# A change to a kernel

A Trainium2 kernel in Tile for eight cores. Each change is traced through the code before it is run; then its result is given, and at the end why.

## The inputs

From the reference program:

~~~python
D_MODEL = 1024
BATCH = 1
SEQ = 256
DEPTH = 2
N_MIXERS = 2
HEAD_DIM = 64
N_HEADS = D_MODEL // HEAD_DIM
MIX_WIDTH = N_HEADS * HEAD_DIM
N_KV_A = max(1, N_HEADS // 8)
N_KV_B = max(1, N_HEADS // 4)
WINDOW = 128
MOBA_BLOCK = 256
MOBA_TOPK = 3
MOBA_Q_CHUNK = 16
ROPE_THETA = 10000.0
NORM_EPS = 1e-5
NEG = -1e30
N_LAYERS_A = (DEPTH + 1) // 2
N_LAYERS_B = DEPTH // 2
IN_A = 2 * MIX_WIDTH + 2 * N_KV_A * HEAD_DIM
IN_B = 2 * MIX_WIDTH + 2 * N_KV_B * HEAD_DIM
kernel_name = "hybrid_swa_sink_moba_gated"
_drawn_inputs = setup_float32
def setup_float32(seed: int = 0) -> dict:
    key = jax.random.key(0)
    ks = jax.random.split(key, 7)
    x = jax.random.normal(ks[0], (BATCH, SEQ, D_MODEL), jnp.float32)
    norm_g = 1.0 + 0.02 * jax.random.normal(ks[1], (DEPTH, D_MODEL), jnp.float32)
    w_in_a = jax.random.normal(ks[2], (N_LAYERS_A, D_MODEL, IN_A), jnp.float32) * D_MODEL ** -0.5
    sinks_a = jax.random.normal(ks[3], (N_LAYERS_A, N_HEADS), jnp.float32)
    w_in_b = jax.random.normal(ks[4], (N_LAYERS_B, D_MODEL, IN_B), jnp.float32) * D_MODEL ** -0.5
    w_out = jax.random.normal(ks[5], (DEPTH, MIX_WIDTH, D_MODEL), jnp.float32) * MIX_WIDTH ** -0.5
    final_g = 1.0 + 0.02 * jax.random.normal(ks[6], (D_MODEL,), jnp.float32)
    return {"x": x, "norm_g": norm_g, "w_in_a": w_in_a, "sinks_a": sinks_a,
            "w_in_b": w_in_b, "w_out": w_out, "final_g": final_g}
def setup_float32(seed=0):
    import zlib
    import numpy as np
    out = dict(_drawn_inputs(seed))
    spreads = {}
    factors = {'norm_g': 8.0, 'sinks_a': 3.151, 'final_g': 2.729}
    for name, (base, spread) in spreads.items():
        noise = np.random.default_rng([zlib.crc32(name.encode()), seed]).standard_normal(out[name].shape)
        drawn = base * np.exp(spread * noise) if base else spread * noise
        out[name] = __import__('jax').numpy.asarray(drawn.astype(out[name].dtype))
    for name, factor in factors.items():
        out[name] = (out[name] * factor).astype(out[name].dtype)
    return out
def setup_inputs():
    return {k: jnp.asarray(v).astype(jnp.bfloat16) for k, v in setup_float32(0).items()}
~~~

## The kernel

This version passes the check below. Lines that stand in the diff are not repeated here, as marked.

~~~python
# ... lines 1 to 5 stand in the diff
AX = mybir.AxisListType
BF = mybir.dt.bfloat16
F32 = mybir.dt.float32
F32R = mybir.dt.float32r
FP16 = mybir.dt.float16
ENG = mybir.EngineType
NEG = -1e30
GROUP = [list(range(8))]
# ... lines 14 to 60 stand in the diff
        tc.manual_schedule(engines={ENG.PE, ENG.Activation, ENG.DVE, ENG.SP}),
    ):
        def T(shape, name, dt=BF):
# ... lines 64 to 312 stand in the diff
~~~

## The check

Each version is built for the chip and then run in the instruction-level simulator with its race detector on. The run must end, and the outputs must be finite and agree with the reference within bounds. A version can fail by a data race, a semaphore race, a deadlock, NaN or inf, wrong values, a read of memory that it has not written, or a refusal by the build. The simulator fills memory that was never written with NaN and refuses most reads of bytes that still belong to an earlier tile. Tile gives a tile its slot at its first write; tiles of one tag take their slots in the order in which the code first writes them, while other ready work may be reordered; a deadlock over slots is found when the kernel is built. The race detector takes semaphore waits and drains, with what follows from them, as order. Queue order serves between TensorE's matmuls and transposes, except in the row-tile case below; on another engine it does not order a compute instruction's write after an earlier compute instruction's read, whatever the distance. It also counts as data races, when nothing orders them, two engines on one PSUM bank and 32-partition quadrant, reads included; two matmuls from different row tiles of one tiling mode into one bank and quadrant; and two Pool instructions in which different Q7 cores both read or both write the same 16 partitions, the cores being counted from each operand's start partition. A wait on an engine's compute instruction covers its earlier compute instructions. Most reads of SBUF or PSUM bytes last written under another tensor's name are refused, padding included.

## Change 1, to the kernel above

~~~diff
--- before.py
+++ after.py
@@ -1,5 +1,4 @@
 import numpy as np
-import ml_dtypes
 from concourse import mybir, bass
 ACT = mybir.ActivationFunctionType
 ALU = mybir.AluOpType
@@ -14,47 +13,18 @@
 def input_shard_spec():
     c = ("core_a", "core_b", "hbm")
     return {"w_out": (None, None, c), "sinks_a": (None, c), "final_g": (c,)}
-def _consts():
-    bf = ml_dtypes.bfloat16
-    i = np.arange(128)
-    ident = np.eye(128, dtype=np.float32)
-    causal = np.where(i[None, :] > i[:, None], NEG, 0.0)
-    swa = np.where(i[None, :] <= i[:, None], NEG, 0.0)
-    rot = np.zeros((64, 64), np.float32)
-    for j in range(32):
-        rot[j + 32, j] = -1.0
-        rot[j, j + 32] = 1.0
-    pq = np.zeros((128, 128), np.float32)
-    pq[:64, :64] = rot
-    pq[64:, 64:] = rot
-    ik = np.zeros((128, 128), np.float32)
-    ik[:64, :64] = np.eye(64)
-    ik[:64, 64:] = np.eye(64)
-    pk = np.zeros((128, 128), np.float32)
-    pk[:64, :64] = rot
-    pk[:64, 64:] = rot
-    sel = np.zeros((128, 64), np.float32)
-    sel[64:, :] = np.eye(64)
-    ones = np.ones((128, 128), np.float32)
-    pack = np.concatenate([ident, -ident, causal, swa, ones, sel], axis=1)
-    rpack = np.concatenate([ident, pq, ik, pk, ones / 32], axis=1)
+def _tables():
     pos = np.arange(256, dtype=np.float32)
     inv = np.float32(10000.0) ** (-np.arange(0, 64, 2, dtype=np.float32) / np.float32(64))
     ang = (pos[:, None] * inv[None, :]).astype(np.float32)
     cos, sin = np.cos(ang).T, np.sin(ang).T
-    tab = np.concatenate([np.tile(cos, (4, 1)), np.tile(sin, (4, 1))], axis=1)
-    return pack.astype(bf), rpack.astype(bf), tab.astype(np.float32)
+    return np.concatenate([np.tile(cos, (4, 1)), np.concatenate([sin, -sin, sin, -sin])], axis=1).astype(np.float32)
 def kernel(tc, ins, outs):
     nc = tc.nc
     x, norm_g, w_a, sinks, w_b, w_out, fg = (
         ins[k] for k in ("x", "norm_g", "w_in_a", "sinks_a", "w_in_b", "w_out", "final_g"))
     out = outs[0]
-    c_pack, c_rpack, c_tab = _consts()
-    d_rp = nc.inline_tensor(c_rpack, name="c_rpack")
-    d_pack = nc.inline_tensor(c_pack, name="c_pack")
-    d_tab = nc.inline_tensor(c_tab, name="c_tab")
-    pid_sp = nc.sync.partition_id()
-    pid_act = nc.scalar.partition_id()
+    d_tab = nc.inline_tensor(_tables(), name="c_tab")
     with (
         tc.sbuf_pool(name="sb", bufs=1) as sb,
         tc.psum_pool(name="ps", bufs=1) as ps,
@@ -64,249 +34,383 @@
             return sb.tile(shape, dt, name=name)
         def P(shape, name, tag, dt=F32):
             return ps.tile(shape, dt, name=name, tag=tag)
-        nc.scalar.preload_act_table_set("natural_log_exp_and_others")
-        eps = T([128, 1], "eps", F32)
-        nc.vector.memset(eps[:], 1e-5)
-        def rstd(o, i, name):
-            ln = T(list(i.shape), f"ln_{name}", F32)
-            nc.scalar.activation(out=ln[:], in_=i, func=ACT.Ln, bias=eps[:i.shape[0]])
-            nc.scalar.activation(out=o, in_=ln[:], func=ACT.Exp, scale=-0.5)
-        x_sb = T([128, 2, 1024], "x_sb")
+        def mm(o, a, b, start=False, stop=False):
+            nc.tensor.matmul(o, a, b, start=start, stop=stop, skip_group_check=True)
+        x_sb = [T([128, 1024], f"x_sb{i}") for i in range(2)]
+        nc.sync.dma_start(out=x_sb[0][:], in_=x[0, 0:128, :])
+        nc.scalar.dma_start(out=x_sb[1][:], in_=x[0, 128:256, :])
+        g_rows = T([8, 128], "g_rows")
+        nc.scalar.dma_start(out=g_rows[:], in_=norm_g[0].rearrange("(k p) -> k p", p=128))
+        pid = nc.sync.partition_id()
+        nc.scalar.preload_act_table_set("exp_and_others")
+        wq, wkv, wz = {}, {}, {}
+        offs = {"a": (w_a, 1024, 1152, 1280, 4), "b": (w_b, 1024, 1280, 1536, 2)}
+        for l in "ab":
+            for d, n in ((wq, "q"), (wkv, "kv"), (wz, "z")):
+                d[l] = T([128, 8, 128], f"w{n}_{l}")
+        def load_w(l, which):
+            w, k0, v0, z0, grp = offs[l]
+            r = w[0].rearrange("(k p) c -> p k c", p=128)
+            for n in which:
+                t, c0, c = {"q": (wq[l][:], pid * 128, 128), "k": (wkv[l][:, :, 0:64], (pid // grp) * 64 + k0, 64),
+                            "v": (wkv[l][:, :, 64:128], (pid // grp) * 64 + v0, 64), "z": (wz[l][:], pid * 128 + z0, 128)}[n]
+                nc.sync.dma_start(out=t, in_=r[:, :, bass.ds(c0, c)])
+        load_w("a", "qkv")
+        tab = T([128, 2, 256], "tab", F32)
+        nc.sync.dma_start(out=tab[:], in_=d_tab[:, :].rearrange("p (a t) -> p a t", a=2))
+        sk = T([128, 2], "sk")
+        nc.scalar.dma_start(out=sk[:], in_=sinks[0:1, :].broadcast_to([128, 2]))
+        load_w("a", "z")
+        xs = T([128, 2, 128], "xs")
+        nc.sync.dma_start(out=xs[:], in_=x[0].rearrange("(n p) d -> p n d", p=128)[:, :, bass.ds(pid * 128, 128)])
+        g1 = T([128, 1], "g1")
+        nc.sync.dma_start(out=g1[:], in_=norm_g[1, bass.ds(pid * 128, 128)].rearrange("(p o) -> p o", o=1))
+        wo = [T([128, 8, 128], f"wo{i}") for i in range(2)]
+        nc.sync.dma_start(out=wo[0][:], in_=w_out[0].rearrange("(k p) c -> p k c", p=128))
+        load_w("b", "qkvz")
+        nc.sync.dma_start(out=wo[1][:], in_=w_out[1].rearrange("(k p) c -> p k c", p=128))
+        fgb = T([128, 128], "fgb")
+        nc.sync.dma_start(out=fgb[:], in_=fg[:].rearrange("(o c) -> o c", o=1).broadcast_to([128, 128]))
         ident = T([128, 128], "ident")
-        xr = x[0].rearrange("(n p) d -> p n d", p=128)
-        nc.sync.dma_start(out=x_sb[:, 0, :], in_=xr[:, 0, :])
-        nc.scalar.dma_start(out=ident[:], in_=d_pack[:, 0:128])
-        nc.scalar.dma_start(out=x_sb[:, 1, :], in_=xr[:, 1, :])
-        g0 = T([128, 8], "g0")
-        nc.scalar.dma_start(out=g0[:], in_=norm_g[0].rearrange("(k p) -> p k", p=128))
-        wq, wkv, wz = {}, {}, {}
-        offs = {"a": (128, 1024, 1152, 1280, 4), "b": (128, 1024, 1280, 1536, 2)}
-        def load_w(l, w, e, pid):
-            _, k0, v0, z0, grp = offs[l]
-            wq[l] = T([128, 8, 128], f"wq_{l}")
-            wkv[l] = T([128, 8, 128], f"wkv_{l}")
-            wz[l] = T([128, 8, 128], f"wz_{l}")
-            r = w[0].rearrange("(k p) c -> p k c", p=128)
-            e.dma_start(out=wq[l][:], in_=r[:, :, bass.ds(pid * 128, 128)])
-            e.dma_start(out=wkv[l][:, :, 0:64], in_=r[:, :, bass.ds((pid // grp) * 64 + k0, 64)])
-            e.dma_start(out=wkv[l][:, :, 64:128], in_=r[:, :, bass.ds((pid // grp) * 64 + v0, 64)])
-            e.dma_start(out=wz[l][:], in_=r[:, :, bass.ds(pid * 128 + z0, 128)])
-        load_w("a", w_a, nc.sync, pid_sp)
-        tab = T([128, 2, 256], "tab", F32)
-        nc.scalar.dma_start(out=tab[:], in_=d_tab[:, :].rearrange("p (a t) -> p a t", a=2))
-        rp = T([128, 5, 128], "rp", F32R)
-        rpb = T([128, 5, 128], "rpb")
-        nc.scalar.dma_start(out=rpb[:], in_=d_rp[:, :].rearrange("p (a t) -> p a t", a=5))
-        nc.gpsimd.tensor_copy(rp[:], rpb[:])
-        idr, pq, ik, pk, o32 = (rp[:, i, :] for i in range(5))
-        pack = T([128, 576], "pack")
-        nc.scalar.dma_start(out=pack[:], in_=d_pack[:, 128:704])
-        negid, causal, swa, ones = (pack[:, 128 * i:128 * i + 128] for i in range(4))
-        sel = pack[:, 512:576]
-        sk = T([128, 2], "sk")
-        nc.gpsimd.dma_start(out=sk[:], in_=sinks[0:1, :].broadcast_to([128, 2]))
-        wo = T([128, 2, 8, 128], "wo")
-        xs = T([128, 2, 128], "xs")
-        nc.sync.dma_start(out=xs[:], in_=xr[:, :, bass.ds(pid_sp * 128, 128)])
-        g1 = T([128, 1], "g1")
-        nc.sync.dma_start(out=g1[:], in_=norm_g[1, bass.ds(pid_sp * 128, 128)].rearrange("(p o) -> p o", o=1))
-        nc.sync.dma_start(out=wo[:, 0], in_=w_out[0].rearrange("(k p) c -> p k c", p=128))
-        load_w("b", w_b, nc.sync, pid_sp)
-        nc.sync.dma_start(out=wo[:, 1], in_=w_out[1].rearrange("(k p) c -> p k c", p=128))
-        fgb = T([128, 128], "fgb")
-        nc.gpsimd.dma_start(out=fgb[:], in_=fg[:].rearrange("(o c) -> o c", o=1).broadcast_to([128, 128]))
+        causal = T([128, 128], "causal")
+        swa = T([128, 128], "swa")
+        pat = dict(base=0, pattern=[[-1, 128]], channel_multiplier=1)
+        nc.gpsimd.memset(ident[:], 0.0)
+        nc.gpsimd.affine_select(out=ident[:], in_=ident[:], compare_op=ALU.not_equal, fill=1.0, **pat)
+        nc.gpsimd.memset(causal[:], 0.0)
+        nc.gpsimd.affine_select(out=causal[:], in_=causal[:], compare_op=ALU.is_ge, fill=NEG, **pat)
+        nc.gpsimd.memset(swa[:], NEG)
+        nc.gpsimd.affine_select(out=swa[:], in_=swa[:], compare_op=ALU.is_ge, fill=0.0, **pat)
+        half = T([128, 2], "half", F32)
+        nc.vector.memset(half[:], -0.5)
+        ones = T([128, 1], "ones")
+        nc.vector.memset(ones[:], 1.0)
+        idr = T([128, 128], "idr", F32R)
+        swp = T([128, 128], "swp", F32R)
+        negid = T([128, 128], "negid")
+        nc.vector.tensor_copy(idr[:], ident[:])
+        v4 = lambda t: t[:].rearrange("p (h b c) -> p h b c", h=2, b=2)
+        for b in range(2):
+            nc.vector.tensor_copy(v4(swp)[:, :, b, :], v4(ident)[:, :, 1 - b, :])
+        idk = T([64, 2, 64], "idk", F32R)
+        swk = T([64, 2, 64], "swk", F32R)
+        for t, w in ((idk, idr), (swk, swp)):
+            nc.vector.tensor_copy(t[:], w[0:64, 0:64].unsqueeze(1).broadcast_to([64, 2, 64]))
+        nc.vector.tensor_scalar(out=negid[:], in0=ident[:], scalar1=-1.0, scalar2=None, op0=ALU.mult)
+        def rstd(o, i):
+            nc.vector.tensor_scalar(out=i, in0=i, scalar1=1e-5, scalar2=None, op0=ALU.add)
+            nc.gpsimd.tensor_tensor(out=o, in0=i, in1=half[:, 0:i.shape[1]], op=ALU.pow)
         junk = T([128, 1024], "junk")
         ssx = T([128, 2], "ssx", F32)
         rs = T([128, 2], "rs", F32)
-        rs_hi = T([128, 2], "rs_hi")
-        rs_lo = T([128, 2], "rs_lo")
+        rs_h = T([128, 2, 2], "rs_h", F32R)
         xT = T([128, 8, 256], "xT", F32R)
+        g0 = T([128, 8], "g0")
+        p_g = P([128, 8], "p_g", "F", BF)
+        px = [P([128, 8, 128], f"px{tt}", "RZ"[tt], BF) for tt in range(2)]
+        nc.tensor.transpose(p_g[:], g_rows[:], ident[0:8, 0:8])
         for tt in range(2):
-            px = P([128, 8, 128], f"px{tt}", f"A{tt}", BF)
             for k in range(8):
-                nc.tensor.transpose(px[:, k, :], x_sb[:, tt, 128 * k:128 * k + 128], ident[:])
-            nc.vector.tensor_tensor(out=xT[:, :, 128 * tt:128 * tt + 128], in0=px[:],
+                nc.tensor.transpose(px[tt][:, k, :], x_sb[tt][:, 128 * k:128 * k + 128], ident[:])
+            nc.scalar.activation(out=junk[:], in_=x_sb[tt][:], func=ACT.Square, scale=1.0 / 32,
+                                 accum_out=ssx[:, tt:tt + 1])
+        nc.vector.tensor_copy(g0[:], p_g[:])
+        for tt in range(2):
+            nc.vector.tensor_tensor(out=xT[:, :, 128 * tt:128 * tt + 128], in0=px[tt][:],
                                     in1=g0[:].unsqueeze(2).broadcast_to([128, 8, 128]), op=ALU.mult)
-            nc.scalar.activation(out=junk[:], in_=x_sb[:, tt, :], func=ACT.Square, scale=1.0 / 32,
-                                 accum_out=ssx[:, tt:tt + 1])
-        rstd(rs[:], ssx[:], "x")
-        nc.vector.tensor_copy(rs_hi[:], rs[:])
-        nc.vector.tensor_tensor(out=rs_lo[:], in0=rs[:], in1=rs_hi[:], op=ALU.subtract)
-        p_rs = P([128, 256], "p_rs", "B0")
-        for tt in range(2):
-            for i, r in enumerate((rs_hi, rs_lo)):
-                nc.tensor.matmul(p_rs[:, 128 * tt:128 * tt + 128], r[:, tt:tt + 1].broadcast_to([128, 128]), ident[:],
-                                 start=(i == 0), stop=(i == 1))
-        rsb = T([128, 256], "rsb", F32)
-        nc.vector.tensor_copy(rsb[:], p_rs[:])
-        wr = {}
-        for n, w, e in (("q", wq["a"], nc.scalar), ("kv", wkv["a"], nc.vector), ("z", wz["a"], nc.scalar)):
-            wr[n] = T([128, 8, 128], f"wr_{n}", F32R)
-            (e.copy if e is nc.scalar else e.tensor_copy)(wr[n][:], w[:])
-        wq["a"], wkv["a"], wz["a"] = wr["q"], wr["kv"], wr["z"]
-        def layer(l, hT, rsb):
-            tabr = T([128, 2, 256], f"tabr_{l}", F32)
+        sk8 = T([128, 2], "sk8")
+        nc.vector.tensor_scalar(out=sk8[:], in0=sk[:], scalar1=8.0, scalar2=None, op0=ALU.mult)
+        rstd(rs[:], ssx[:])
+        nc.vector.tensor_copy(rs_h[:, 0], rs[:])
+        nc.vector.tensor_tensor(out=rs_h[:, 1], in0=rs[:], in1=rs_h[:, 0], op=ALU.subtract)
+        def masks(l):
+            s = P([128, 2, 512], f"p_s_{l}", "S")
+            t = P([128, 2, 512], f"p_t_{l}", "T")
+            for h in range(2):
+                mm(s[:, h, 0:128], ident[:], causal[:], start=True)
+                mm(s[:, h, 258:386], ident[:], causal[:])
+                if l == "a":
+                    mm(s[:, h, 130:258], ident[:], swa[:])
+                    mm(s[:, h, 128:129], ident[:], sk8[:, h:h + 1])
+                    mm(s[:, h, 386:387], ident[:], sk8[:, h:h + 1])
+                mm(t[:, h, 0:128], causal[:], ident[:], start=True)
+                mm(t[:, h, 256:384], causal[:], ident[:])
+                if l == "a":
+                    mm(t[:, h, 128:256], swa[:], ident[:])
+            return s, t
+        class Layer:
+            def __init__(self, l):
+                self.l = l
+                self.S, self.T = masks(l)
+                self.qk = P([128, 2, 256], f"p_qk_{l}", "A0")
+                self.t12 = [T([128, 2, 2, 128], f"t12_{l}{tt}", F32R) for tt in range(2)]
+                self.vt = T([128, 256], f"vt_{l}", FP16)
+                self.qks = [T([128, 2, 128], f"qk_{l}{tt}", F32R) for tt in range(2)]
+                self.v = [T([128, 64], f"v_{l}{tt}", FP16) for tt in range(2)]
+                self.zs = T([128, 256], f"zs_{l}", F32)
+                self.gz = T([128, 256], f"gz_{l}", F32)
+                self.m = [T([128, 2], f"m_{l}{tt}") for tt in range(2)]
+                self.og = [T([128, 128], f"og_{l}{tt}", FP16) for tt in range(2)]
+            def cols(self, tt):
+                return slice(128 * tt, 128 * tt + 128)
+            def t_mul(self, tt, tab):
+                c = self.cols(tt)
+                for j in range(2):
+                    nc.vector.tensor_tensor(out=self.t12[tt][:, j], in0=self.qk[:, :, c],
+                                            in1=tab[:, j:j + 1, c].broadcast_to([128, 2, 128]), op=ALU.mult)
+            def v_mul(self, tt, rsb):
+                c = self.cols(tt)
+                nc.vector.tensor_tensor(out=self.vt[64:128, c], in0=self.qk[64:128, 1, c], in1=rsb[64:128],
+                                        op=ALU.mult)
+            def rope(self, tt):
+                if tt == 0:
+                    self.r = P([128, 2, 256], f"p_r_{self.l}", "R")
+                r, t = self.r, self.t12[tt]
+                c = self.cols(tt)
+                mm(r[:, 0, c], idr[:], t[:, 0, 0], start=(tt == 0))
+                mm(r[:, 0, c], swp[:], t[:, 1, 0])
+                for j, w in enumerate((idk, swk)):
+                    mm(r[:, 1, c], w[:].rearrange("p a b -> p (a b)"), t[0:64, j, 1],
+                       stop=(j == 1))
+            def v_tr(self, tt):
+                mm(self.S[:, tt, 400:464], self.vt[64:128, self.cols(tt)], ident[64:128, 64:128], stop=True)
+            def v_ev(self, tt):
+                nc.scalar.copy(self.v[tt][:], self.S[:, tt, 400:464])
+            def scores(self, tt):
+                for h in range(2):
+                    d = slice(64 * h, 64 * h + 64)
+                    q = self.qks[tt][d, 0, :]
+                    if tt == 0:
+                        mm(self.S[:, h, 0:128], q, self.qks[0][d, 1, :], stop=True)
+                    else:
+                        for b in range(2):
+                            mm(self.S[:, h, 130 + 128 * b:258 + 128 * b], q, self.qks[b][d, 1, :], stop=True)
+                for h in range(2):
+                    d = slice(64 * h, 64 * h + 64)
+                    q = self.qks[tt][d, 0, :]
+                    for b in range(tt + 1):
+                        mm(self.T[:, h, 128 * (tt + b):128 * (tt + b) + 128], self.qks[b][d, 1, :], q)
+            def max(self, tt):
+                n = 128 * (tt + 1) + (self.l == "a")
+                c = 130 * tt
+                nc.vector.tensor_reduce(out=self.m[tt][:], in_=self.S[:, :, c:c + n], axis=AX.X, op=ALU.max)
+            def sub_max(self, tt):
+                for h in range(2):
+                    w = self.m[tt][:, h:h + 1].broadcast_to([128, 128])
+                    if tt == 0:
+                        mm(self.T[:, h, 0:128], w, negid[:], stop=True)
+                    else:
+                        mm(self.T[:, h, 128:384], w, negid[:].unsqueeze(1).broadcast_to([128, 2, 128]), stop=True)
+            def sink_exp(self, tt):
+                e = T([128, 2], f"e{tt}", F32)
+                self.e = T([128, 2], f"eb{tt}")
+                nc.vector.tensor_tensor(out=e[:], in0=sk8[:], in1=self.m[tt][:], op=ALU.subtract)
+                nc.scalar.activation(out=self.e[:], in_=e[:], func=ACT.Exp, scale=0.125)
+            def exp(self, tt):
+                self.p = T([128, 2, 128 * (tt + 1)], f"pT_{self.l}{tt}")
+                nc.scalar.activation(out=self.p[:], in_=self.T[:, :, 128 * tt:128 * (2 * tt + 1)], func=ACT.Exp,
+                                     scale=0.125)
+            def z_ev(self, rsb):
+                for t, r in rsb:
+                    nc.vector.scalar_tensor_tensor(out=self.zs[:, t], in0=self.z[:, t], scalar=0.5, in1=r,
+                                                   op0=ALU.mult, op1=ALU.mult)
+                th = T([128, 256], f"th_{self.l}", F32)
+                nc.scalar.activation(out=th[:], in_=self.zs[:], func=ACT.Tanh)
+                nc.vector.scalar_tensor_tensor(out=self.gz[:], in0=th[:], scalar=1.0, in1=self.zs[:], op0=ALU.add,
+                                               op1=ALU.mult)
+            def pv(self, tt):
+                if tt == 0:
+                    self.o = P([128, 512], f"p_o_{self.l}", "Z")
+                p, o = self.p, self.o
+                den = self.S[:, 0, 480 + 2 * tt:482 + 2 * tt]
+                if self.l == "a":
+                    mm(den, ident[:], self.e[:])
+                for h in range(2):
+                    for b in range(tt + 1):
+                        mm(den[:, h:h + 1], p[:, h, 128 * b:128 * b + 128], ones[:], stop=(b == tt))
+                rf = T([128, 2], f"rf_{self.l}{tt}", FP16)
+                with nc.allow_low_precision("1/den is in (0, 1]; og is fp16 too"):
+                    nc.vector.reciprocal(rf[:], den)
+                for h in range(2):
+                    d = slice(64 * h, 64 * h + 64)
+                    for b in range(tt + 1):
+                        mm(o[d, self.cols(tt)], self.v[b][:], p[:, h, 128 * b:128 * b + 128],
+                           start=(b == 0 and tt == 0), stop=(b == tt))
+                u = T([128, 128], f"u_{self.l}{tt}", F32)
+                nc.vector.tensor_tensor(out=u[:], in0=o[:, self.cols(tt)], in1=self.gz[:, self.cols(tt)], op=ALU.mult)
+                c = slice(256 + 128 * tt, 384 + 128 * tt)
+                for h in range(2):
+                    mm(o[64 * h:64 * h + 64, c], rf[:, h:h + 1].broadcast_to([128, 64]), ident[:], stop=True)
+                nc.vector.tensor_tensor(out=self.og[tt][:], in0=u[:], in1=o[:, c], op=ALU.mult)
+        oa = [T([128, 8, 128], f"oa{i}", FP16) for i in range(2)]
+        ha = [T([128, 8, 128], f"ha{i}", FP16) for i in range(2)]
+        sa = [T([128, 8, 1], f"sa{i}", F32) for i in range(2)]
+        ob = [T([128, 8, 128], f"ob{i}", FP16) for i in range(2)]
+        fa = [T([128, 8, 130], f"fa{i}") for i in range(2)]
+        with tc.collective(replica_groups=GROUP, shared_outs=[t[:] for g in (oa, ha, sa, ob, fa) for t in g],
+                           sems=10) as cc:
+            sems = iter(cc.sems)
+            def send(dst, src):
+                s = next(sems)
+                i = cc.remote_dma_broadcast_einops(dst, src, remote_sem=s, repeat="R p f -> S p R f")
+                return lambda: cc.wait_inc(s, i, acquire=[dst])
+            A = Layer("a")
+            p_rs = P([128, 256], "p_rs", "F")
+            for tt in range(2):
+                for i in range(2):
+                    mm(p_rs[:, 128 * tt:128 * tt + 128], rs_h[:, i, tt:tt + 1].broadcast_to([128, 128]), idr[:],
+                       start=(i == 0 and tt == 0), stop=(i == 1))
+            wr = {n: T([128, 8, 128], f"wr_{n}", F32R) for n in ("q", "kv", "z")}
+            nc.scalar.copy(wr["q"][:, 0:4], wq["a"][:, 0:4])
+            nc.scalar.copy(wr["q"][:, 4:8], wq["a"][:, 4:8])
+            rsb = T([128, 256], "rsb", F32)
+            nc.scalar.copy(rsb[:], p_rs[:])
+            nc.vector.tensor_copy(wr["kv"][:, :, 0:64], wkv["a"][:, :, 0:64])
+            nc.vector.tensor_copy(wr["kv"][:, :, 64:128], wkv["a"][:, :, 64:128])
+            tabr = T([128, 2, 256], "tabr", F32)
             nc.vector.tensor_tensor(out=tabr[:], in0=tab[:], in1=rsb[:].unsqueeze(1).broadcast_to([128, 2, 256]),
                                     op=ALU.mult)
-            p_qk = P([128, 2, 256], f"p_qk_{l}", "A0")
-            for i, w in enumerate((wq[l], wkv[l])):
+            for i, n in enumerate(("q", "kv")):
                 for k in range(8):
-                    nc.tensor.matmul(p_qk[:, i, :], w[:, k, :], hT[:, k, :], start=(k == 0), stop=(k == 7))
-            p_z = P([128, 256], f"p_z_{l}", "A1")
+                    mm(A.qk[:, i, :], wr[n][:, k, :], xT[:, k, :], start=(k == 0 and i == 0), stop=(k == 7))
+            A.t_mul(0, tabr)
+            A.v_mul(0, rsb[:, 0:128])
+            A.rope(0)
+            A.v_tr(0)
+            nc.scalar.copy(A.qks[0][:], A.r[:, :, 0:128])
+            A.t_mul(1, tabr)
+            A.v_mul(1, rsb[:, 128:256])
+            nc.scalar.copy(wr["z"][:, 0:4], wz["a"][:, 0:4])
+            nc.vector.tensor_copy(wr["z"][:, 4:8], wz["a"][:, 4:8])
+            A.scores(0)
+            A.rope(1)
+            A.v_tr(1)
+            nc.scalar.copy(A.qks[1][:], A.r[:, :, 128:256])
+            A.max(0)
+            A.sub_max(0)
+            A.sink_exp(0)
+            A.exp(0)
+            A.v_ev(0)
+            A.scores(1)
+            A.z = P([128, 256], "p_z_a", "A0")
             for k in range(8):
-                nc.tensor.matmul(p_z[:], wz[l][:, k, :], hT[:, k, :], start=(k == 0), stop=(k == 7))
-            t12 = T([128, 2, 2, 256], f"t12_{l}", F32R)
-            for j in range(2):
-                nc.vector.tensor_tensor(out=t12[:, j], in0=p_qk[:],
-                                        in1=tabr[:, j:j + 1, :].broadcast_to([128, 2, 256]), op=ALU.mult)
-            vt = T([128, 256], f"vt_{l}", FP16)
-            nc.vector.tensor_tensor(out=vt[64:128], in0=p_qk[64:128, 1, :], in1=rsb[64:128], op=ALU.mult)
-            zs = T([128, 256], f"zs_{l}", F32)
-            nc.vector.tensor_tensor(out=zs[:], in0=p_z[:], in1=rsb[:], op=ALU.mult)
-            p_s = P([128, 2, 512], f"p_s_{l}", "S")
-            p_t = P([128, 2, 512], f"p_t_{l}", "ST")
-            sink = l == "a"
-            for h in range(2):
-                mm = lambda o, a, b, **kw: nc.tensor.matmul(o, a, b, skip_group_check=True, **kw)
-                mm(p_s[:, h, 0:128], ident[:], causal, start=True, stop=False)
-                mm(p_s[:, h, 258:386], ident[:], causal, start=False, stop=False)
-                if sink:
-                    mm(p_s[:, h, 130:258], ident[:], swa, start=False, stop=False)
-                    mm(p_s[:, h, 128:129], ident[:], sk8[:, h:h + 1], start=False, stop=False)
-                    mm(p_s[:, h, 386:387], ident[:], sk8[:, h:h + 1], start=False, stop=False)
-                mm(p_t[:, h, 0:128], causal, ident[:], start=True, stop=False)
-                mm(p_t[:, h, 256:384], causal, ident[:], start=False, stop=False)
-                if sink:
-                    mm(p_t[:, h, 128:256], swa, ident[:], start=False, stop=False)
-            p_r = P([128, 2, 256], f"p_r_{l}", "A0")
-            for i, (a, b) in enumerate(((idr, pq), (ik, pk))):
-                nc.tensor.matmul(p_r[:, i, :], a, t12[:, 0, i, :], start=True, stop=False)
-                nc.tensor.matmul(p_r[:, i, :], b, t12[:, 1, i, :], start=False, stop=True)
-            p_v = P([128, 2, 64], f"p_v_{l}", "B0")
-            for st in range(2):
-                nc.tensor.matmul(p_v[:, st, :], vt[64:128, 128 * st:128 * st + 128], sel[64:128], start=True, stop=True)
-            qk = T([128, 2, 256], f"qk_{l}", F32R)
-            nc.scalar.copy(qk[:], p_r[:])
-            v_sb = T([128, 2, 64], f"v_{l}", FP16)
-            nc.vector.tensor_copy(v_sb[:], p_v[:])
-            for h in range(2):
-                d = slice(64 * h, 64 * h + 64)
-                mm(p_s[:, h, 0:128], qk[d, 0, 0:128], qk[d, 1, 0:128], start=False, stop=False)
-                mm(p_s[:, h, 130:386], qk[d, 0, 128:256], qk[d, 1, 0:256], start=False, stop=True)
-            for h in range(2):
-                d = slice(64 * h, 64 * h + 64)
-                mm(p_t[:, h, 0:256], qk[d, 1, 0:128], qk[d, 0, 0:256], start=False, stop=False)
-                mm(p_t[:, h, 256:384], qk[d, 1, 128:256], qk[d, 0, 128:256], start=False, stop=False)
-            ez = T([128, 256], f"ez_{l}", F32)
-            zc = T([128, 256], f"zc_{l}", F32)
-            nc.gpsimd.tensor_scalar(out=zc[:], in0=zs[:], scalar1=-60.0, scalar2=None, op0=ALU.max)
-            nc.scalar.activation(out=ez[:], in_=zc[:], func=ACT.Exp, scale=-1.0)
-            m = T([128, 2, 2], f"m_{l}")
-            n1 = 129 if sink else 128
-            n2 = 257 if sink else 256
-            nc.vector.tensor_reduce(out=m[:, 0, :], in_=p_s[:, :, 0:n1], axis=AX.X, op=ALU.max)
-            nc.vector.tensor_reduce(out=m[:, 1, :], in_=p_s[:, :, 130:130 + n2], axis=AX.X, op=ALU.max)
-            for h in range(2):
-                mm(p_t[:, h, 0:128], m[:, 0, h:h + 1].broadcast_to([128, 128]), negid, start=False, stop=False)
-                mm(p_t[:, h, 128:384], m[:, 1, h:h + 1].broadcast_to([128, 128]),
-                   negid.unsqueeze(1).broadcast_to([128, 2, 128]), start=False, stop=True)
-            if sink:
-                e4 = T([128, 2, 2], "e4", F32)
-                e4b = T([128, 2, 2], "e4b")
-                nc.vector.tensor_tensor(out=e4[:], in0=sk8[:].unsqueeze(1).broadcast_to([128, 2, 2]), in1=m[:],
-                                        op=ALU.subtract)
-                nc.scalar.activation(out=e4b[:], in_=e4[:], func=ACT.Exp, scale=0.125)
-            pT = T([128, 2, 384], f"pT_{l}")
-            nc.scalar.activation(out=pT[:], in_=p_t[:, :, 0:384], func=ACT.Exp, scale=0.125)
-            p_o = P([128, 512], f"p_o_{l}", "A1")
-            for h in range(2):
-                d = slice(64 * h, 64 * h + 64)
-                mm(p_o[d, 256:512], ones[:, 0:64], pT[:, h, 0:256], start=True, stop=False)
-                mm(p_o[d, 384:512], ones[:, 0:64], pT[:, h, 256:384], start=False, stop=False)
-                if sink:
-                    for tt in range(2):
-                        mm(p_o[d, 256 + 128 * tt:384 + 128 * tt], e4b[:, tt, h:h + 1].broadcast_to([128, 64]), ident[:],
-                           start=False, stop=False)
-                mm(p_o[d, 0:256], v_sb[:, 0, :], pT[:, h, 0:256], start=False, stop=False)
-                mm(p_o[d, 128:256], v_sb[:, 1, :], pT[:, h, 256:384], start=False, stop=True)
-            u = T([128, 256], f"u_{l}", F32)
-            nc.vector.scalar_tensor_tensor(out=u[:], in0=ez[:], scalar=1.0, in1=p_o[:, 256:512], op0=ALU.add,
-                                           op1=ALU.mult)
-            nc.scalar.activation(out=u[:], in_=u[:], func=ACT.Ln)
-            nc.scalar.activation(out=u[:], in_=u[:], func=ACT.Exp, scale=-1.0)
-            nc.vector.tensor_tensor(out=u[:], in0=u[:], in1=zs[:], op=ALU.mult)
-            og = T([128, 256], f"og_{l}", FP16)
-            nc.vector.tensor_tensor(out=og[:], in0=p_o[:, 0:256], in1=u[:], op=ALU.mult)
-            return og
-        sk8 = T([128, 2], "sk8")
-        nc.vector.tensor_scalar(out=sk8[:], in0=sk[:], scalar1=8.0, scalar2=None, op0=ALU.mult)
-        o_all = T([128, 8, 256], "o_all", FP16)
-        h_all = T([128, 8, 256], "h_all", FP16)
-        ss_all = T([8, 256], "ss_all", F32R)
-        o2_all = T([128, 8, 256], "o2_all", FP16)
-        f_all = T([128, 8, 260], "f_all")
-        with tc.collective(replica_groups=GROUP, shared_outs=[o_all[:], h_all[:], ss_all[:], o2_all[:], f_all[:]],
-                           sems=5) as cc:
-            og = layer("a", xT, rsb)
-            i = cc.remote_dma_broadcast_einops(o_all[:], og[:], remote_sem=cc.sems[0], repeat="R p f -> S p R f")
-            cc.wait_inc(cc.sems[0], i, acquire=[o_all[:]])
+                mm(A.z[:], wr["z"][:, k, :], xT[:, k, :], start=(k == 0), stop=(k == 7))
+            A.max(1)
+            A.z_ev([(slice(0, 256), rsb[:])])
+            A.sub_max(1)
+            A.pv(0)
+            wait_o = [send(oa[0][:], A.og[0][:])]
+            A.sink_exp(1)
+            A.exp(1)
+            A.v_ev(1)
+            A.pv(1)
+            wait_o.append(send(oa[1][:], A.og[1][:]))
             p_h = P([128, 256], "p_h", "A0")
             for tt in range(2):
-                nc.tensor.matmul(p_h[:, 128 * tt:128 * tt + 128], xs[:, tt, :], ident[:], start=(tt == 0), stop=False,
-                                 skip_group_check=True)
-            for r in range(8):
-                nc.tensor.matmul(p_h[:], wo[:, 0, r, :], o_all[:, r, :], start=False, stop=(r == 7),
-                                 skip_group_check=True)
-            hg = T([128, 256], "hg", FP16)
-            nc.vector.tensor_scalar(out=hg[:], in0=p_h[:], scalar1=g1[:], scalar2=None, op0=ALU.mult)
-            sq = T([128, 256], "sq", F32R)
-            nc.scalar.activation(out=sq[:], in_=p_h[:], func=ACT.Square)
-            i = cc.remote_dma_broadcast_einops(h_all[:], hg[:], remote_sem=cc.sems[1], repeat="R p f -> S p R f")
-            p_ss = P([128, 256], "p_ss", "B0")
-            nc.tensor.matmul(p_ss[:], o32, sq[:], start=True, stop=True)
-            ssr = T([1, 256], "ssr", F32R)
-            nc.vector.tensor_copy(ssr[:], p_ss[0:1, :])
-            i2 = cc.remote_dma_broadcast_einops(ss_all[:], ssr[:], remote_sem=cc.sems[2], repeat="R p f -> S (R p) f")
-            cc.wait_inc(cc.sems[1], i, acquire=[h_all[:]])
-            cc.wait_inc(cc.sems[2], i2, acquire=[ss_all[:]])
+                mm(p_h[:, 128 * tt:128 * tt + 128], xs[:, tt, :], ident[:], start=(tt == 0))
             p_f = P([128, 2, 128], "p_f", "F")
             for tt in range(2):
-                nc.tensor.matmul(p_f[:, tt, :], ident[:], xs[:, tt, :], start=(tt == 0), stop=False,
-                                 skip_group_check=True)
+                mm(p_f[:, tt, :], ident[:], xs[:, tt, :], start=(tt == 0))
+            p_ss = P([128, 4], "p_ss", "R")
+            hg = [T([128, 128], f"hg{i}", FP16) for i in range(2)]
+            wait_h, wait_s = [], []
+            sq = [T([128, 128], f"sq{i}", F32R) for i in range(2)]
+            o32 = T([128, 2], "o32", F32R)
+            nc.vector.tensor_scalar(out=o32[:], in0=ident[:, 0:2], scalar1=0.0, scalar2=1.0 / 1024, op0=ALU.mult,
+                                    op1=ALU.add)
+            ssc = [T([128, 1], f"ssc{i}", F32) for i in range(2)]
+            for tt in range(2):
+                c = slice(128 * tt, 128 * tt + 128)
+                wait_o[tt]()
                 for r in range(8):
-                    nc.tensor.matmul(p_f[:, tt, :], o_all[:, r, 128 * tt:128 * tt + 128], wo[:, 0, r, :], start=False,
-                                     stop=False, skip_group_check=True)
-            p_sb = P([128, 256], "p_sb", "B0")
-            nc.tensor.matmul(p_sb[:], o32[0:8, :], ss_all[:], start=True, stop=True)
-            rsb2 = T([128, 256], "rsb2", F32)
-            rstd(rsb2[:], p_sb[:], "h")
-            og2 = layer("b", h_all, rsb2)
-            i = cc.remote_dma_broadcast_einops(o2_all[:], og2[:], remote_sem=cc.sems[3], repeat="R p f -> S p R f")
-            cc.wait_inc(cc.sems[3], i, acquire=[o2_all[:]])
+                    mm(p_h[:, c], wo[0][:, r, :], oa[tt][:, r, :], stop=(r == 7))
+                nc.vector.tensor_scalar(out=hg[tt][:], in0=p_h[:, c], scalar1=g1[:], scalar2=None, op0=ALU.mult)
+                nc.scalar.activation(out=sq[tt][:], in_=p_h[:, c], func=ACT.Square)
+                wait_h.append(send(ha[tt][:], hg[tt][:]))
+                mm(p_ss[:, 2 * tt:2 * tt + 2], sq[tt][:], o32[:], start=(tt == 0), stop=True)
+                nc.vector.tensor_copy(ssc[tt][:], p_ss[:, 2 * tt:2 * tt + 1])
+                wait_s.append(send(sa[tt][:], ssc[tt][:]))
+            B = Layer("b")
             for tt in range(2):
                 for r in range(8):
-                    nc.tensor.matmul(p_f[:, tt, :], o2_all[:, r, 128 * tt:128 * tt + 128], wo[:, 1, r, :], start=False,
-                                     stop=(r == 7 and tt == 1), skip_group_check=True)
-            pay = T([128, 260], "pay")
-            ssp = pay[:, 256:260].bitcast(F32)
-            nc.vector.tensor_tensor(out=pay[:, 0:256].rearrange("p (a c) -> p a c", a=2), in0=p_f[:],
-                                    in1=fgb[:].unsqueeze(1).broadcast_to([128, 2, 128]), op=ALU.mult)
-            for tt in range(2):
+                    mm(p_f[:, tt, :], oa[tt][:, r, :], wo[0][:, r, :])
+            B.z = P([128, 256], "p_z_b", "Z")
+            rs2 = T([128, 2], "rs2", F32)
+            rs2r = T([128, 2], "rs2r", F32R)
+            def proj(tt):
+                c = B.cols(tt)
+                for k in range(8):
+                    mm(B.qk[:, 0, c], wq["b"][:, k, :], ha[tt][:, k, :], start=(k == 0 and tt == 0), stop=(k == 7))
+                for k in range(8):
+                    mm(B.qk[:, 1, c], wkv["b"][:, k, :], ha[tt][:, k, :], stop=(k == 7))
+            def zproj(tt):
+                c = B.cols(tt)
+                for k in range(8):
+                    mm(B.z[:, c], wz["b"][:, k, :], ha[tt][:, k, :], start=(k == 0 and tt == 0), stop=(k == 7))
+            rsp = [T([128, 128], f"rsp{i}", F32) for i in range(2)]
+            def stat(tt):
+                ss = T([128, 1], f"ss2{tt}", F32)
+                nc.vector.tensor_reduce(out=ss[:], in_=sa[tt][:, :, 0], axis=AX.X, op=ALU.add)
+                rstd(rs2r[:, tt:tt + 1], ss[:])
+                pr = B.T[:, tt, 384:512]
+                mm(pr, rs2r[:, tt:tt + 1].broadcast_to([128, 128]), idr[:], stop=True)
+                nc.scalar.copy(rsp[tt][:], pr)
+            def qk_ev(tt):
+                nc.vector.tensor_tensor(out=B.qks[tt][:], in0=B.r[:, :, B.cols(tt)],
+                                        in1=rsp[tt][:].unsqueeze(1).broadcast_to([128, 2, 128]), op=ALU.mult)
+            for tt in range(2):
+                wait_h[tt]()
+                wait_s[tt]()
+            proj(0)
+            stat(0)
+            B.t_mul(0, tab)
+            proj(1)
+            B.rope(0)
+            B.v_mul(0, rsp[0][:])
+            stat(1)
+            zproj(0)
+            B.v_tr(0)
+            qk_ev(0)
+            B.t_mul(1, tab)
+            B.scores(0)
+            B.rope(1)
+            zproj(1)
+            B.max(0)
+            B.v_mul(1, rsp[1][:])
+            qk_ev(1)
+            B.sub_max(0)
+            B.exp(0)
+            B.v_ev(0)
+            B.v_tr(1)
+            B.scores(1)
+            B.z_ev([(slice(0, 128), rsp[0][:]), (slice(128, 256), rsp[1][:])])
+            B.max(1)
+            B.sub_max(1)
+            B.pv(0)
+            wait_b = [send(ob[0][:], B.og[0][:])]
+            B.exp(1)
+            B.v_ev(1)
+            B.pv(1)
+            wait_b.append(send(ob[1][:], B.og[1][:]))
+            pay = [T([128, 130], f"pay{i}") for i in range(2)]
+            wait_f = []
+            for tt in range(2):
+                wait_b[tt]()
+                for r in range(8):
+                    mm(p_f[:, tt, :], ob[tt][:, r, :], wo[1][:, r, :], stop=(r == 7))
+                nc.vector.tensor_tensor(out=pay[tt][:, 0:128], in0=p_f[:, tt, :], in1=fgb[:], op=ALU.mult)
                 nc.scalar.activation(out=junk[:, 0:128], in_=p_f[:, tt, :], func=ACT.Square, scale=1.0 / 32,
-                                     accum_out=ssp[:, tt:tt + 1])
-            i = cc.remote_dma_broadcast_einops(f_all[:].bitcast(F32), pay[:].bitcast(F32), remote_sem=cc.sems[4], repeat="R p f -> S p R f")
-            cc.wait_inc(cc.sems[4], i, acquire=[f_all[:]])
+                                     accum_out=pay[tt][:, 128:130].bitcast(F32))
+                wait_f.append(send(fa[tt][:].bitcast(F32), pay[tt][:].bitcast(F32)))
+            for tt in range(2):
+                wait_f[tt]()
+        res = [T([128, 8, 128], f"res{i}") for i in range(2)]
         ssf = T([128, 2], "ssf", F32)
-        fss = f_all[:].bitcast(F32)
-        nc.vector.tensor_reduce(out=ssf[:], in_=fss[:, :, 128:130].rearrange("p r t -> p t r"), axis=AX.X, op=ALU.add)
         rsf = T([128, 2], "rsf", F32)
-        rstd(rsf[:], ssf[:], "f")
-        res = T([128, 2, 8, 128], "res")
-        outr = out[0].rearrange("(n p) d -> p n d", p=128)
         for tt in range(2):
-            src = f_all[:, :, 128 * tt:128 * tt + 128]
-            if tt == 0:
-                nc.vector.tensor_scalar(out=res[:, tt], in0=src, scalar1=rsf[:, tt:tt + 1], scalar2=None, op0=ALU.mult)
-            else:
-                nc.scalar.mul(res[:, tt], src, rsf[:, tt:tt + 1])
-            (nc.sync if tt == 0 else nc.scalar).dma_start(out=outr[:, tt, :], in_=res[:, tt].rearrange("p r c -> p (r c)"))
+            nc.vector.tensor_reduce(out=ssf[:, tt:tt + 1], in_=fa[tt][:].bitcast(F32)[:, :, 64], axis=AX.X, op=ALU.add)
+            rstd(rsf[:, tt:tt + 1], ssf[:, tt:tt + 1])
+            nc.vector.tensor_scalar(out=res[tt][:], in0=fa[tt][:, :, 0:128], scalar1=rsf[:, tt:tt + 1], scalar2=None,
+                                    op0=ALU.mult)
+            (nc.sync if tt == 0 else nc.scalar).dma_start(out=out[0, 128 * tt:128 * tt + 128, :],
+                                                          in_=res[tt][:].rearrange("p r c -> p (r c)"))
~~~

### Trace

1. The diff in order.
- `_consts` becomes `_tables`: the masks and identities are now built on chip by `affine_select`, and `sin` carries the rotation sign.
- `x_sb` is split into two tiles, `g_rows` is transposed through PSUM, and `mm` always passes `start` explicitly, False by default.
- `rstd` moves to a Pool `pow`.
- `masks(l)` fills tags S and T. `Layer` holds per-half methods: `rope` (R), `v_tr` (S, columns 400:464), `scores` (S and T), `pv` (Z, with the denominator in S 480:484).
- The collective gets ten shared outputs and `sems=10`, and the sends are split per token half.
- Layer b interleaves `proj`, `stat`, `zproj` and the Layer methods. The final norm runs per half.

2. PSUM space. S and T are [128, 2, 512] F32, two banks each. A0, R, Z and F hold at most 2 KiB each, one bank apiece. The sum is 2+2+4 = 8 banks, which fits exactly.

3. Do the one-slot tags close a cycle?
- F: `p_g`, `p_rs`, `p_f`. `rsb` reads `p_rs` before the first `p_f` write.
- R: `px0`, `A.r`, `p_ss`, `B.r`. `p_ss` is read by `ssc` before `B.rope(0)`.
- Z: `px1`, `A.o`, `B.z`, `B.o`. `z_ev` reads `B.z` before `B.pv(0)`.
- A0: `A.qk`, `A.z`, `p_h`, `B.qk`. `t_mul(1)` and `v_mul(1)` precede A.z; `z_ev` precedes p_h; `hg` and `sq` precede `proj(0)`.
- S and T: `B = Layer("b")` follows `A.pv(1)`.
Every old tile's last access stands earlier in the code, so no cycle appears.

4. Do the written-bits hold with `start` only once per bank? In `masks`, `mm(s[:, h, 0:128], ..., start=True)` clears bank h for all four quadrants. Columns 130:258 (layer b), 400:464 and 480:484 then have clear bits and are overwritten at first. `B.T[:, tt, 384:512]` is written once per bank, also clear. In `rope`, only `tt == 0` starts, on r[:, 0, 0:128]; the other three regions find clear bits. `proj` starts once on qk[:, 0, 0:128]. In `pv`, h=0 and h=1 start on different quadrant pairs (0:64 and 64:128), so neither clears the other. Sums are right.

5. Rotation. `swp` puts ident column block 1-b at b, so output j < 32 takes row j+32 times `-sin`, and output j+32 takes row j times `sin`. This matches the old `rot`. `idk` and `swk` duplicate the key into both halves.

6. Max ranges. Layer a, tt=0: 0:129, sink at 128. tt=1: c=130, n=257, so 130:387, sink at 386. Layer b: 0:128 and 130:386. All bytes were written. Gate: zs = z/2, times (1+tanh(z/2)), is silu.

7. Semaphores and payload. Sends: oa 2, ha 2, sa 2, ob 2, fa 2, ten in all against `sems=10`, each taken once. fa viewed as F32 is [128, 8, 65]; index 64 covers bf16 columns 128:130, where `accum_out` writes. Consistent.

8. Row tiles. Which matmuls contract over 64 rows? `scores`: `q = self.qks[tt][d, 0, :]`, d = 0:64 for h=0 and 64:128 for h=1, writing S bank h and T bank h. So within `scores` each row tile keeps its own bank. `v_tr`: `mm(self.S[:, tt, 400:464], self.vt[64:128, ...], ident[64:128, 64:128])`, row tile 64, 128 output partitions, bank tt. Question: does `v_tr` meet row tile 0 in one bank?
- tt=0: row tile 64 writes S bank 0. `scores(0)`, h=0, is row tile 0 writing S bank 0, columns 0:128, all quadrants.
- tt=1: row tile 64 writes S bank 1, where h=1 is row tile 64 too. No clash.
So the tt=0 pair is of one tiling mode (64 rows by 128 columns), in the same bank and quadrants, from different row tiles. The old kernel had `p_v` in its own tag B0.

9. Is that pair ordered? Layer a, TensorE stream: `A.rope(0)`, `A.v_tr(0)`, then `A.scores(0)` with nothing between on that engine. `scores(0)` needs `qks[0]`, made by `nc.scalar.copy(A.qks[0][:], A.r[:, :, 0:128])`. That copy reads A.r, so its wait reaches the last matmul of `rope(0)`, which precedes `v_tr(0)`. The wait of `scores(0)` on ACT therefore covers `rope(0)` and not `v_tr(0)`. The reader of `v_tr(0)`'s result, `A.v_ev(0)`, comes after `scores(0)` in the code and cannot help. `A.v_mul(0)` is upstream of `v_tr(0)`. No completion of `v_tr(0)` is awaited before `scores(0)`.

10. Does queue order serve? The Trainium skill's PSUM page states that different row tiles may not access one PSUM bank at the same time, that software must synchronise them, and that such a pair raises the collision error. The check likewise excludes row tiles from TensorE queue order. Bank tracking in the scheduler leaves two TensorE instructions to queue order, so no semaphore is added.

11. Layer b: `zproj(0)`, `B.v_tr(0)`, `qk_ev(0)`, `t_mul(1)`, `B.scores(0)`. On TensorE, `v_tr(0)` is again directly before `scores(0)`. `qk_ev(0)` waits on `B.r`, written by `rope(0)`, well before `v_tr(0)`. The same pair recurs.

12. Other 64-row matmuls: `idk` and `swk` in `rope` use row tile 0 into R only, with full-height ones beside them. `pv` contracts over 128. No further row-tile pair shows.

13. Forecast. Values, slots and bits trace through as correct, and the new Pool `pow` and `affine_select` operands lie in SBUF. One fault stands: `v_tr(0)` and `scores(0)` h=0 write S bank 0 from row tiles 64 and 0 with nothing between. It depends on program order alone and so is expected on every schedule, as a PSUM data race already in layer a.

Verdict before the run: it fails with a data race (chance of passing: 23 in 100).

### Result

The version failed with a data race.

~~~text
concourse.bass_interp.WorkerRaceCondition: Worker process crashed during simulation: 1 (exit code 1), 2 (exit code 1), 3 (exit code 1), 4 (exit code 1), 5 (exit code 1), 6 (exit code 1), 7 (exit code 1), 8 (exit code 1)
Worker 1 raised bass_rust.PsumBankConflict: PSUM bank conflict (core 0): PE WRITE(p_s_a_217) and the earlier PE WRITE(p_s_a_217) both use PSUM bank 3, partitions 0-31, and nothing orders them: the earlier instruction is PE instruction #92 and engine PE is only synchronized with PE instructions through #90. PSUM collision: two Tensor Engine matmuls from different row tiles (stationary operands at SBUF partitions 64 and 0, tiling mode 64x128) write the same PSUM bank quadrant (partitions 0-127 and 0-127) without ordering. The PE array runs different row tiles of one tiling mode concurrently; on  [cut]
Prior Instruction I-289 :  PE Matmult out=[dt.float32@p_s_a_217_set+400:[[1024, 128], [1, 64]]] in=[dt.bfloat16@ident_139_set+8256:[[128, 64], [1, 64]], dt.float16@vt_a_238_set+16384:[[256, 64], [1, 128]]] start_tensor_calc=False stop_tensor_calc=True tile_size=(64, 128) tile_position=(64, 0) ldweights=False  layer=timed_kernel
Current Instruction I-296 :  PE Matmult wait:S[Activation_88]>=6 out=[dt.float32@p_s_a_217_set:[[1024, 128], [1, 128]]] in=[dt.float32r@qk_a0_239_set+128:[[256, 64], [1, 128]], dt.float32r@qk_a0_239_set:[[256, 64], [1, 128]]] start_tensor_calc=False stop_tensor_calc=True tile_size=(64, 128) tile_position=(0, 0)  layer=timed_kernel
Prior Instruction Traceback:
File "kernel.py", line 279, in kernel
A.v_tr(0)
File "kernel.py", line 176, in v_tr
mm(self.S[:, tt, 400:464], self.vt[64:128, self.cols(tt)], ident[64:128, 64:128], stop=True)
File "kernel.py", line 38, in mm
nc.tensor.matmul(o, a, b, start=start, stop=stop, skip_g
~~~

## Trying a fix

Steps 8 and 9 found it: I-289 (PE #92, row tile 64) is `A.v_tr(0)`, I-296 (row tile 0) is `A.scores(0)` at h=0, both in bank 3; PE is synchronised only through #90. Contracting `v_tr` over all 128 rows removes the pair, in layer b too.

~~~diff
--- before.py
+++ after.py
@@ -161,5 +161,5 @@
             def v_mul(self, tt, rsb):
                 c = self.cols(tt)
-                nc.vector.tensor_tensor(out=self.vt[64:128, c], in0=self.qk[64:128, 1, c], in1=rsb[64:128],
+                nc.vector.tensor_tensor(out=self.vt[:, c], in0=self.qk[:, 1, c], in1=rsb,
                                         op=ALU.mult)
             def rope(self, tt):
@@ -174,5 +174,5 @@
                        stop=(j == 1))
             def v_tr(self, tt):
-                mm(self.S[:, tt, 400:464], self.vt[64:128, self.cols(tt)], ident[64:128, 64:128], stop=True)
+                mm(self.S[:, tt, 400:464], self.vt[:, self.cols(tt)], ident[:, 64:128], stop=True)
             def v_ev(self, tt):
                 nc.scalar.copy(self.v[tt][:], self.S[:, tt, 400:464])
~~~

A full-height matmul is not another row tile of the 64-row mode, so queue order serves, as it does between `masks` and `scores`. Columns 64:128 of `ident` are zero in rows 0:64, so the key rows now in `vt` add exact zeros while finite in FP16. Slots and written-bits stay as they were. The main risk is a later fault, in the split sends, the Pool `pow` or layer b, that this early stop hid. Chance of passing: 77 in 100.

The patched version passed the check.

The pass confirms that with both `v_tr` operands at full height the reported pair is gone in both layers, and that no second fault was hidden behind it for these inputs; the patched version was not run on a chip. The patch cures the fault and adds no wait. It gives up the 64-row contraction: `v_mul` now also scales the key rows, whose products vanish only while they are finite in FP16.

## Why change 1 failed

The deciding rule is in the message and in the Trainium skill's PSUM page: matmuls from different row tiles of one tiling mode may not write one bank and quadrant at once, and queue order does not separate them. Before the change `p_v` had tag "B0", a bank apart from `p_s`.

On a chip the two writes could collide whenever the two matmuls overlap in time, since nothing orders them: the PSUM page gives error 1004 for such pairs at 4 or more fp32 columns, and these write 64 and 128.

The trace in hindsight. The forecast was right. Steps 8 and 9 decided it, and they hold. The result bears out step 10's statement: the build added no order between the two TensorE writes. Step 11's second instance in layer b was not run in the failing version, since layer a stopped first; the patched version lacks it, because both layers use the changed `v_mul` and `v_tr`. Step 8 calls tag "B0" the old `p_v`'s own, although `p_rs`, `p_ss` and `p_sb` used it too; what counted was that it was another bank than that of `p_s`.

To carry over. When a change moves a matmul that contracts over 64 rows or fewer into a PSUM bank shared with others, list each writer's row tile in that bank, and for each differing pair of one tiling mode that shares a quadrant find the wait or drain that covers the earlier matmul, directly or through a TensorE instruction after it.
